# Depthwise convolution split between the vector engine and GpSimd, with the conv-norm output moved into a shared branch buffer

A Trainium2 kernel in Tile, reviewed for correctness before it was run.

## The reference

~~~python
import math
import jax, jax.numpy as jnp
from jax import lax
import numpy as np
D_MODEL = 1024
BATCH = 1
SEQ = 512
DEPTH = 1
EPS = 1e-6
CONV_CH = D_MODEL
CONV_K = 31
CONV_PAD = (CONV_K - 1) // 2
ATTN_HEADS = 8
ATTN_DH = 64
ATTN_QK = ATTN_HEADS * 2 * ATTN_DH
ATTN_V = ATTN_HEADS * 2 * ATTN_DH
Q_BLOCK = 128
SGU_WIDTH = D_MODEL
SGU_GROUPS = 8
SGU_GROUP_DIM = SGU_WIDTH // SGU_GROUPS
CHUNK = 128
N_BRANCH = 3
D_FF = 4 * D_MODEL
COL_SIZES = (CONV_CH, CONV_CH, ATTN_QK, ATTN_QK, ATTN_V, SGU_WIDTH, SGU_WIDTH, N_BRANCH * D_MODEL)
SPLITS = tuple(int(s) for s in np.cumsum(COL_SIZES)[:-1])
W_IN_COLS = int(sum(COL_SIZES))
kernel_name = "hybrid_conv_diffattn_sgu_encoder"
def rms_norm(x, g):
    xf = x.astype(jnp.float32)
    y = xf * lax.rsqrt(jnp.mean(xf * xf, axis=-1, keepdims=True) + EPS)
    return (y * g.astype(jnp.float32)).astype(x.dtype)
def layer_norm(x, g, b):
    xf = x.astype(jnp.float32)
    mu = jnp.mean(xf, axis=-1, keepdims=True)
    xc = xf - mu
    y = xc * lax.rsqrt(jnp.mean(xc * xc, axis=-1, keepdims=True) + EPS)
    return (y * g.astype(jnp.float32) + b.astype(jnp.float32)).astype(x.dtype)
def alibi_slopes(n_heads):
    return jnp.exp2(-8.0 * jnp.arange(1, n_heads + 1, dtype=jnp.float32) / n_heads)
def depthwise_conv(x, w, b):
    c = x.shape[-1]
    y = lax.conv_general_dilated(
        x, w[:, None, :].astype(x.dtype), window_strides=(1,),
        padding=[(CONV_PAD, CONV_PAD)],
        dimension_numbers=("NWC", "WIO", "NWC"), feature_group_count=c)
    return y + b.astype(x.dtype)
def diff_attention(q, k, v, lam, slopes):
    b, s = q.shape[0], q.shape[1]
    nb = s // Q_BLOCK
    scale = ATTN_DH ** -0.5
    pos = jnp.arange(s, dtype=jnp.float32)
    qb = q.reshape(b, nb, Q_BLOCK, ATTN_HEADS, 2, ATTN_DH).transpose(1, 0, 2, 3, 4, 5)
    qpos = pos.reshape(nb, Q_BLOCK)
    kf = k.astype(jnp.float32)
    vf = v.astype(jnp.float32)
    def block(args):
        qblk, tq = args
        sc = jnp.einsum("bqhjd,bkhjd->bhjqk", qblk.astype(jnp.float32), kf) * scale
        dist = jnp.abs(tq[:, None] - pos[None, :])
        sc = sc - slopes[None, :, None, None, None] * dist[None, None, None]
        p = jax.nn.softmax(sc, axis=-1)
        a = p[:, :, 0] - lam * p[:, :, 1]
        return jnp.einsum("bhqk,bkhe->bqhe", a, vf)
    o = lax.map(block, (qb, qpos))
    return o.transpose(1, 0, 2, 3, 4).reshape(b, s, ATTN_HEADS, 2 * ATTN_DH).astype(q.dtype)
def spatial_gating(u, v, w_s, b_s):
    b, s, _ = v.shape
    n = s // CHUNK
    vc = v.reshape(b, n, CHUNK, SGU_GROUPS, SGU_GROUP_DIM)
    mixed = jnp.einsum("gts,bnsgc->bntgc", w_s.astype(v.dtype), vc) + b_s.T.astype(v.dtype)[None, None, :, :, None]
    return u * mixed.reshape(b, s, SGU_WIDTH)
def setup_inputs(seed: int = 0) -> dict:
    key = jax.random.key(seed)
    ks = jax.random.split(key, 32)
    f32 = jnp.float32
    L, D = DEPTH, D_MODEL
    def nrm(k, shape, scale):
        return jax.random.normal(k, shape, f32) * scale
    def gain(k, shape):
        return 1.0 + 0.02 * jax.random.normal(k, shape, f32)
    return {
        "x": jax.random.normal(ks[0], (BATCH, SEQ, D), f32),
        "norm_mix_pre": gain(ks[1], (L, D)),
        "norm_mix_post": gain(ks[2], (L, D)),
        "w_in": nrm(ks[3], (L, D, W_IN_COLS), D ** -0.5),
        "b_gate": nrm(ks[4], (L, N_BRANCH * D), 0.02),
        "conv_w": nrm(ks[5], (L, CONV_K, CONV_CH), CONV_K ** -0.5),
        "conv_b": nrm(ks[6], (L, CONV_CH), 0.02),
        "conv_ln_g": gain(ks[7], (L, CONV_CH)),
        "conv_ln_b": nrm(ks[8], (L, CONV_CH), 0.02),
        "lam_q1": nrm(ks[9], (L, ATTN_DH), 0.1),
        "lam_k1": nrm(ks[10], (L, ATTN_DH), 0.1),
        "lam_q2": nrm(ks[11], (L, ATTN_DH), 0.1),
        "lam_k2": nrm(ks[12], (L, ATTN_DH), 0.1),
        "subln_g": gain(ks[13], (L, 2 * ATTN_DH)),
        "sgu_ln_g": gain(ks[14], (L, SGU_WIDTH)),
        "sgu_ln_b": nrm(ks[15], (L, SGU_WIDTH), 0.02),
        "sgu_w": nrm(ks[16], (L, SGU_GROUPS, CHUNK, CHUNK), CHUNK ** -0.5),
        "sgu_b": gain(ks[17], (L, SGU_GROUPS, CHUNK)),
        "w_proj_conv": nrm(ks[18], (L, CONV_CH, D), CONV_CH ** -0.5),
        "w_proj_attn": nrm(ks[19], (L, ATTN_V, D), ATTN_V ** -0.5),
        "w_proj_sgu": nrm(ks[20], (L, SGU_WIDTH, D), SGU_WIDTH ** -0.5),
        "w_out": nrm(ks[21], (L, D, D), D ** -0.5),
        "norm_ffn_pre": gain(ks[22], (L, D)),
        "norm_ffn_post": gain(ks[23], (L, D)),
        "w_ffn_up": nrm(ks[24], (L, D, D_FF), D ** -0.5),
        "w_ffn_down": nrm(ks[25], (L, D_FF, D), D_FF ** -0.5),
    }
def reference(x, norm_mix_pre, norm_mix_post, w_in, b_gate, conv_w, conv_b, conv_ln_g, conv_ln_b,
              lam_q1, lam_k1, lam_q2, lam_k2, subln_g, sgu_ln_g, sgu_ln_b, sgu_w, sgu_b,
              w_proj_conv, w_proj_attn, w_proj_sgu, w_out, norm_ffn_pre, norm_ffn_post,
              w_ffn_up, w_ffn_down):
    b, s, _ = x.shape
    slopes = alibi_slopes(ATTN_HEADS)
    for l in range(DEPTH):
        h = rms_norm(x, norm_mix_pre[l])
        z = h @ w_in[l]
        za, zb, q, k, v, su, sv, gl = jnp.split(z, SPLITS, axis=-1)
        a = za * jax.nn.sigmoid(zb)
        a = depthwise_conv(a, conv_w[l], conv_b[l])
        a = jax.nn.silu(layer_norm(a, conv_ln_g[l], conv_ln_b[l]))
        y_a = a @ w_proj_conv[l]
        lam_init = 0.8 - 0.6 * math.exp(-0.3 * l)
        lam = (jnp.exp(jnp.sum(lam_q1[l].astype(jnp.float32) * lam_k1[l].astype(jnp.float32)))
               - jnp.exp(jnp.sum(lam_q2[l].astype(jnp.float32) * lam_k2[l].astype(jnp.float32)))
               + lam_init)
        o = diff_attention(q.reshape(b, s, ATTN_HEADS, 2, ATTN_DH),
                           k.reshape(b, s, ATTN_HEADS, 2, ATTN_DH),
                           v.reshape(b, s, ATTN_HEADS, 2 * ATTN_DH), lam, slopes)
        o = rms_norm(o, subln_g[l]) * (1.0 - lam_init)
        y_b = o.reshape(b, s, ATTN_V) @ w_proj_attn[l]
        gu = jax.nn.gelu(su, approximate=False)
        gv = layer_norm(jax.nn.gelu(sv, approximate=False), sgu_ln_g[l], sgu_ln_b[l])
        y_c = spatial_gating(gu, gv, sgu_w[l], sgu_b[l]) @ w_proj_sgu[l]
        g_a, g_b, g_c = jnp.split(jax.nn.sigmoid(gl + b_gate[l]), N_BRANCH, axis=-1)
        mix = (g_a * y_a + g_b * y_b + g_c * y_c) @ w_out[l]
        x = x + rms_norm(mix, norm_mix_post[l])
        h = rms_norm(x, norm_ffn_pre[l])
        f = jnp.square(jax.nn.relu(h @ w_ffn_up[l])) @ w_ffn_down[l]
        x = x + rms_norm(f, norm_ffn_post[l])
    return x
_first_inputs = setup_inputs
def setup_inputs(seed=0):
    import zlib
    import numpy as np
    out = dict(_first_inputs(seed))
    spreads = {}
    factors = {'norm_mix_post': 3.738,
     'b_gate': 8.0,
     'conv_b': 4.414,
     'conv_ln_g': 39.144,
     'conv_ln_b': 41.32,
     'lam_q1': 34.571,
     'lam_k1': 51.145,
     'subln_g': 33.504,
     'sgu_ln_g': 43.593,
     'sgu_ln_b': 42.437,
     'sgu_b': 43.699,
     'norm_ffn_pre': 13.283,
     'norm_ffn_post': 18.311,
     'lam_q2': 8.0,
     'lam_k2': 8.0}
    for name, (base, spread) in spreads.items():
        noise = np.random.default_rng([zlib.crc32(name.encode()), seed]).standard_normal(out[name].shape)
        drawn = base * np.exp(spread * noise) if base else spread * noise
        out[name] = __import__('jax').numpy.asarray(drawn.astype(out[name].dtype))
    for name, factor in factors.items():
        out[name] = (out[name] * factor).astype(out[name].dtype)
    return out
_narrow_inputs = setup_inputs
def setup_inputs(seed=0):
    out = dict(_narrow_inputs(seed))
    wider = {'conv_ln_g': 5.14,
     'conv_ln_b': 5.11,
     'sgu_ln_g': 5.1,
     'sgu_ln_b': 5.1,
     'sgu_b': 5.11,
     'norm_ffn_post': 3.32}
    for name, times in wider.items():
        mean = out[name].mean()
        out[name] = (mean + times * (out[name] - mean)).astype(out[name].dtype)
    return out
_drawn_inputs = setup_inputs
def setup_inputs(seed=0):
    import zlib
    import numpy as np
    out = dict(_drawn_inputs(seed))
    spreads = {}
    factors = {}
    for name, (base, spread) in spreads.items():
        noise = np.random.default_rng([zlib.crc32(name.encode()), seed]).standard_normal(out[name].shape)
        drawn = base * np.exp(spread * noise) if base else spread * noise
        out[name] = __import__('jax').numpy.asarray(drawn.astype(out[name].dtype))
    for name, factor in factors.items():
        out[name] = (out[name] * factor).astype(out[name].dtype)
    return out
~~~

## The kernel before

This version passed the check below.

Parts that the change does not touch are left out, as marked.

~~~python
from contextlib import ExitStack
import concourse.bass as bass
import concourse.tile as tile
from concourse import mybir
from concourse.masks import make_identity
from concourse._compat import with_exitstack
F32 = mybir.dt.float32
F32R = mybir.dt.float32r
AF = mybir.ActivationFunctionType
ALU = mybir.AluOpType
AX = mybir.AxisListType
PSUM = bass.MemoryType.PSUM
DRAM = bass.MemoryType.DRAM
P = 128
S = 512
D = 1024
KT = D // P
TT = S // P
H = 8
DFF = 4096
FT = DFF // P
CK = 31
PAD = 15
EPS = 1e-6
LAM_INIT = 0.2
SCALE = 64 ** -0.5
BIG = 2.0 ** 64
LATE = {1: [2], 3: [3], 5: [4], 6: [5], 7: [6, 7]}
AHEAD = 5
CONVG = 11
NORM = 1
TURN = {(2, 2): 0, (3, 2): 1, 1: 2, 2: 3}
W0AT = 1
LOWP = 3000
SHIFT = 112
ZA, ZB, QO, KO, VO, SU, SV, GL = 0, 1024, 2048, 3072, 4096, 5120, 6144, 7168
@with_exitstack
def encoder_layer(ctx: ExitStack, tc: tile.TileContext, a: dict, out: bass.AP):
    nc = tc.nc
    vec, act, pool = nc.vector, nc.scalar, nc.gpsimd
    class pe:
        @staticmethod
# ... lines 43 to 47 left out
    def mk(name, bufs=1, **kw):
        return tc.tile_pool(name=name, bufs=bufs, reuse_waits="tile", **kw)
# ... lines 50 to 66 left out
    GLU_LATE = sum(len(l) for l in late.values())
    for c in range(KT - GLU_LATE):
        specs += [cols("w_in", ZB + c * P), cols("w_in", ZA + c * P)]
    def spec_v(pr):
        return [rows4("w_in", k, VO + pr * 256) for k in (0, 4)]
    def spec_qk(h):
        return [cols("w_in", QO + h * P), cols("w_in", KO + h * P)]
# ... lines 74 to 89 left out
    EARLY = 6
    specs += [cols("w_in", GL + n * P) for n in range(EARLY)]
    for n in range(KT):
        specs += [cols("w_in", GL + n * P)] if n >= EARLY else []
        specs += [cols("w_proj_conv", n * P)]
    xp = {"pool": None, "set": range(len(specs) + 4, len(specs) + 9)}
    for nh in range(2):
        specs += [rows("w_out", k, nh * 512) for k in range(0, KT, 2)]
    PLAIN = 4
    for n in range(PLAIN):
        specs += [cols("w_ffn_up", n * P)]
    def pad(stack, name, n):
        stack.enter_context(mk(name)).tile([P, n // 4], F32, tag=name, name=name)
# ... lines 103 to 106 left out
    def load_to(n):
        while len(loaded) < min(n, len(specs)):
            if len(loaded) in xp["set"] and xp["pool"] is None:
                break
            src = specs[len(loaded)]
            m = src.shape[2]
            raw = wp.tile([P, 1024], F32, tag="raw", bufs=3, name="w_raw")
            p, n_ = (xp["pool"], 5) if len(loaded) in xp["set"] else (wp, 3)
            hi = p.tile([P, 1024], F32R, tag="hi", bufs=n_, name="w_hi")
            lo = p.tile([P, 1024], F32R, tag="lo", bufs=n_, name="w_lo")
            nc.sync.dma_start(raw.rearrange("p (k c) -> p k c", c=m), src)
            act.activation(hi, raw, AF.Copy)
            vec.tensor_tensor(lo, raw, f32(hi[:, :]), op=ALU.subtract)
            loaded.append((hi.rearrange("p (k c) -> p k c", c=m), lo.rearrange("p (k c) -> p k c", c=m)))
    def take(m=1, ahead=2):
        i = taken[0]
# ... lines 123 to 127 left out
    hp = ctx.enter_context(mk("hp"))
    ps = {"pool": None, "a": 4, "b": 4}
    def banks(stack, na):
        ps.update(pool=stack.enter_context(mk(f"ps{na}", space=PSUM)), a=na, b=8 - na)
    def bank(tag):
        return ps["pool"].tile([P, 512], F32, tag=tag, bufs=ps[tag], name=f"ps_{tag}")
    ph = ExitStack()
    banks(ph, 4)
    ident = cp.tile([P, P], F32, tag="ident", name="ident")
    make_identity(nc, ident)
    eps_t = cp.tile([P, 1], F32, tag="eps", name="eps_t")
    pool.memset(eps_t, EPS)
    big = ExitStack()
    cq = big.enter_context(mk("cq"))
    eps_s = cq.tile([P, 1], F32, tag="epss", name="eps_s")
    pool.memset(eps_s, EPS * 2.0 ** -40)
    def bcast(p, tag, src, n):
        t = p.tile([P, n], F32, tag=tag, name=tag)
        pool.dma_start(t, src.partition_broadcast(P))
        return t
    def eps_with(p, ss, scale):
        e = p.tile([P, 1], F32, tag="rs_e", bufs=4, name="rs_e")
        vec.tensor_scalar(e, ss, scale, EPS, op0=ALU.mult, op1=ALU.add)
        return e
    def rstd_of(p, ss, scale, eps=EPS, eps_tile=None, n=1, steps=1):
        v = p.tile([P, n], F32, tag=f"rs_v{n}", bufs=4 if n == 1 else 1, name="rs_v")
        vec.tensor_scalar(v, ss, scale, eps, op0=ALU.mult, op1=ALU.add)
        s = p.tile([P, n], F32, tag=f"rs_s{n}", bufs=4 if n == 1 else 1, name="rs_s")
        act.activation(s, ss, AF.Sqrt, bias=eps_t if eps_tile is None else eps_tile, scale=scale)
        r = p.tile([P, n], F32, tag=f"rs_r{n}", bufs=4 if n == 1 else 1, name="rs_r")
        vec.reciprocal(r, s)
        for _ in range(steps):
            if n == 1:
                vec.scalar_tensor_tensor(s, v, r, r, op0=ALU.mult, op1=ALU.mult)
            else:
                vec.tensor_tensor(s, v, r, op=ALU.mult)
                vec.tensor_tensor(s, s, r, op=ALU.mult)
            vec.tensor_scalar(s, s, -0.5, 1.5, op0=ALU.mult, op1=ALU.add)
            vec.tensor_tensor(r, r, s, op=ALU.mult)
        return r
# ... lines 168 to 183 left out
    def unit_gen(b, w, mov, tk=slice(0, S)):
        for kt in range(KT):
            mm3(b, [t[:, kt] for t in w], [t[:, kt, tk] for t in mov], kt == 0, kt == KT - 1)
            yield
    def run(g):
        for _ in g:
# ... lines 190 to 192 left out
    def held(name, tag, dt, at=(0, 16)):
        return [hp.tile([P, KT // 2 * S + n], dt, tag=tag + h_, name=name)[:, o:o + KT // 2 * S]
# ... lines 195 to 208 left out
    with mk("p0") as p0:
        gpre = p0.tile([P, D], F32, tag="gpre", name="gpre")
        act.dma_start(gpre, a["norm_mix_pre"].partition_broadcast(P))
        warm = p0.tile([P, 1], F32, tag="warm", name="warm")
        act.activation(warm, eps_t, AF.Sqrt)
        zero = p0.tile([P, S], F32R, tag="zero", name="zero")
# ... lines 215 to 221 left out
        for t in range(TT):
            xx = p0.tile([P, D], F32, tag="xx", bufs=4, name="xx")
            nc.sync.dma_start(xx, x[t * P:(t + 1) * P, :])
            xt.append(xx)
            if t == W0AT:
                load_to(1)
        evac = {}
        def norm_x(t):
            sq = p0.tile([P, D], F32, tag="sq", bufs=2, name="sq")
            ss = p0.tile([P, 1], F32, tag="ss", bufs=4, name="ss")
            i = act.activation(sq, xt[t], AF.Square, accum_out=ss)
            if t > 1:
                tc.add_manual_dep(i.ins, evac[t - 2].name, mybir.DependencyInfo(
                    mybir.DependencyClass.NoSync, mybir.DependencyReason.DATA), reason="order")
            r = rstd_of(p0, ss, 1.0 / D)
            hs = p0.tile([P, D], F32, tag="hs", bufs=2, name="hs")
            vec.scalar_tensor_tensor(hs, xt[t], r, gpre, op0=ALU.mult, op1=ALU.mult)
            evac[t] = to_T(hs, hh, hl, t)
        hT = (hh, hl)
        norm_x(0)
        keep_warm(3)
        norm_x(1)
        keep_warm(2)
        first = take(3, 0)
        fb = [bank("a") for _ in first]
        for n, w in enumerate(first):
            if n == 0:
                for i, (sw, m) in enumerate(((0, 0), (1, 0), (0, 1))):
                    for kt in range(KT):
                        pe.matmul(fb[0][:, 0:256], w[sw][:, kt], hT[m][:, kt, 0:256], start=i + kt == 0,
                                  stop=(i, kt) == (2, KT - 1))
            else:
                run(unit_gen(fb[n][:, 0:256], w, hT, slice(0, 256)))
            if n < 2:
                norm_x(2 + n)
        for n, w in enumerate(first):
            run(unit_gen(fb[n][:, 256:512], w, hT, slice(256, 512)))
        rowsrc = [("conv_b", 8), ("conv_ln_g", 8), ("conv_ln_b", 8), ("b_gate", 24), ("subln_g", 1), ("sgu_b", 8)]
        prow = p0.tile([P, P], F32, tag="prow", name="prow")
        pool.memset(prow, 0.0)
        off, col = 0, {}
        for n, k in rowsrc:
            pool.dma_start(prow[off:off + k, :], a[n].rearrange("(r c) -> r c", c=P) if len(a[n].shape) == 1 else a[n])
            col[n] = off
            off += k
        cw = p0.tile([32, D], F32, tag="cw", name="cw")
        pool.memset(cw, 0.0)
        pool.dma_start(cw[0:CK, :], a["conv_w"])
        pcol = cq.tile([P, P], F32, tag="pcol", name="pcol")
        b = bank("b")
        pe.transpose(b[:, 0:P], prow, ident)
        for c in range(KT):
            pe.transpose(b[:, P + c * 32:P + (c + 1) * 32], cw[:, c * P:(c + 1) * P], ident[0:32, 0:32])
        vec.tensor_copy(pcol, b[:, 0:P])
        convw = cq.tile([P, KT, 32], F32, tag="convw", name="convw")
        vec.tensor_copy(convw, b[:, P:P + KT * 32].rearrange("p (k j) -> p k j", j=32))
        def pc(n, i=0):
            return pcol[:, col[n] + i:col[n] + i + 1]
        sub08 = cq.tile([P, 1], F32, tag="sub08", name="sub08")
        vec.tensor_scalar(sub08, pc("subln_g"), 1.0 - LAM_INIT, None, op0=ALU.mult)
    pad(big, "pad2", 160)
    cvp = big.enter_context(mk("cvp"))
    apad = cvp.tile([P, KT, S + 2 * PAD], F32, tag="apad", name="apad")
    pool.memset(apad[:, :, 0:PAD], 0.0)
    pool.memset(apad[:, :, PAD + S:], 0.0)
    pad(big, "pad3", 64)
    mixp = big.enter_context(mk("mixp"))
    def conv_taps():
        for c in range(KT):
            acc = cvp.tile([P, S], F32, tag="acc", name="acc")
            vec.tensor_scalar(acc, apad[:, c, CK - 1:CK - 1 + S], convw[:, c, CK - 1:CK], pc("conv_b", c),
                              op0=ALU.mult, op1=ALU.add)
            yield
            for j in range(CK - 2, -1, -1):
                o = acc if j else apad[:, c, 0:S]
                vec.scalar_tensor_tensor(o, apad[:, c, j:j + S], convw[:, c, j:j + 1], acc,
                                         op0=ALU.mult, op1=ALU.add)
                yield
    taps = conv_taps()
    def conv(n, behind):
        with tc.issue_after(behind.ins):
            keep = tc.cur_priority
            tc.cur_priority = keep + LOWP
            for _ in range(n):
                next(taps, None)
            tc.cur_priority = keep + (tc.cur_priority - keep - LOWP)
    att = ExitStack()
    ap_ = att.enter_context(mk("att"))
    def glu_gate(bb, p):
        sg = p.tile([P, S], F32, tag="e", bufs=4, name="sg")
        act.activation(sg, bb, AF.Sigmoid)
        return sg
    def glu_out(c, ba, sg):
        conv(CONVG, vec.tensor_tensor(apad[:, c, PAD:PAD + S], ba, sg, op=ALU.mult))
    def glu(c, p):
        wb, wa = take(2)
        bb = bank("a")
        yield from unit_gen(bb, wb, hT)
        sg = glu_gate(bb, p)
        ba = bank("a")
        yield from unit_gen(ba, wa, hT)
        glu_out(c, ba, sg)
    glu_out(0, fb[1], glu_gate(fb[0], ap_))
    sg1 = glu_gate(fb[2], ap_)
    (w,) = take(1)
    b = bank("a")
    unit(b, w, hT)
    glu_out(1, b, sg1)
    for c in range(2, KT - GLU_LATE):
        run(glu(c, ap_))
    lam2 = []
    for i in (1, 2):
        lq = bcast(ap_, f"lq{i}", a[f"lam_q{i}"], 64)
        lk = bcast(ap_, f"lk{i}", a[f"lam_k{i}"], 64)
        pr = ap_.tile([P, 64], F32, tag="lpr", name="lpr")
        sm = cq.tile([P, 1], F32, tag=f"lsm{i}", name="lsm")
        vec.tensor_tensor(pr, lq, lk, op=ALU.mult)
        vec.reduce_sum(sm, pr, axis=AX.X)
        e = cq.tile([P, 1], F32, tag=f"le{i}", name="le")
        act.activation(e, sm, AF.Exp)
        lam2.append(e)
    nlam = cq.tile([P, 1], F32, tag="nlam", name="nlam")
    vec.tensor_tensor(nlam, lam2[1], lam2[0], op=ALU.subtract)
    vec.tensor_scalar(nlam, nlam, -LAM_INIT, None, op0=ALU.add)
    dist = ap_.tile([P, 896], F32, tag="dist", bufs=2, name="dist")
    pool.iota(dist, [[-1, 896]], base=384, channel_multiplier=1, allow_small_or_imprecise_dtypes=True)
    al = ap_.tile([P, 896], F32, tag="dist", bufs=2, name="al")
    vec.scalar_tensor_tensor(al, dist, -1.0, dist, op0=ALU.mult, op1=ALU.max)
    ob = mixp.tile([P, TT, H, P], F32, tag="mix", name="ob")
    oss = cq.tile([P, TT, H], F32, tag="oss", name="oss")
    ph.close()
    ph = ExitStack()
    banks(ph, 4)
    def proj_qk(h, got):
        wq, wk = take(2)
        bq = bank("a")
        yield from unit_gen(bq, wq, hT)
        qh = ap_.tile([P, 2, S], F32R, tag="qh", bufs=2, name="qh")
        ql = ap_.tile([P, 2, S], F32R, tag="ql", bufs=2, name="ql")
        for j, (s0, s1) in enumerate(((0, 64), (64, 0))):
            src = bq[s0:s0 + 64, :]
            hi, lo = qh[s0:s0 + 64, j], ql[s0:s0 + 64, j]
            act.activation(hi, src, AF.Copy, scale=-SCALE)
            vec.scalar_tensor_tensor(lo, src, -SCALE, f32(hi), op0=ALU.mult, op1=ALU.subtract)
            nc.sync.dma_start(f32(qh[s1:s1 + 64, j]), f32(qh[s0:s0 + 64, j]))
            nc.sync.dma_start(f32(ql[s1:s1 + 64, j]), f32(ql[s0:s0 + 64, j]))
        bk = bank("a")
        yield from unit_gen(bk, wk, hT)
        kk = ap_.tile([P, 2, S], F32R, tag="kk", bufs=2, name="kk")
        for j, (s0, s1) in enumerate(((0, 64), (64, 0))):
# ... lines 372 to 375 left out
    def proj_v(pr, got):
        w0, w1 = take(2)
        vh = ap_.tile([P, TT, 256], F32R, tag="vh", bufs=2, name="vh")
        vl = ap_.tile([P, TT, 256], F32R, tag="vl", bufs=2, name="vl")
        for t in range(TT):
            b = bank("a")
            tk = slice(t * P, (t + 1) * P)
            for kt in range(KT):
                mm3(b[:, 0:256], (hh[:, kt, tk], hl[:, kt, tk]), [w[:, kt % 4] for w in (w0, w1)[kt // 4]],
                    kt == 0, kt == KT - 1)
                if kt % 2:
                    yield
            split_psum(vh[:, t], vl[:, t], b[:, 0:256])
        got["v", pr] = vh, vl
    state = {"al": al}
    def head(h, got):
        qh, ql, kk = got["qk", h]
        nal = ap_.tile([P, 896], F32, tag="dist", bufs=2, name="al")
        act.activation(nal, state["al"], AF.Copy, scale=0.5)
        state["al"] = nal
        ath = ap_.tile([P, TT, S], F32R, tag="ath", bufs=1, name="ath")
        atl = ap_.tile([P, TT, S], F32R, tag="atl", bufs=1, name="atl")
        ats = {}
        def scores(q):
            tk = slice(q * P, (q + 1) * P)
            ex = []
            for j in range(2):
# ... lines 403 to 405 left out
                m = ap_.tile([P, 1], F32, tag="m", bufs=6, name="m")
                vec.tensor_tensor_reduce(b, b, nal[:, 384 - q * P:896 - q * P], 1.0, 3.0e38,
                                         ALU.add, ALU.min, m)
                e = ap_.tile([P, S], F32, tag="e", bufs=4, name="e")
                l = ap_.tile([P, 1], F32, tag="l", bufs=6, name="l")
                act.activation(e, b, AF.Exp, bias=m, scale=-1.0, accum_out=l)
                r = ap_.tile([P, 1], F32, tag="r", bufs=6, name="r")
                vec.reciprocal(r, l)
                ex.append((e, r))
            c1 = ap_.tile([P, 1], F32, tag="c1", bufs=4, name="c1")
            vec.tensor_tensor(c1, ex[1][1], nlam, op=ALU.mult)
            at = ap_.tile([P, S], F32, tag="at", bufs=4, name="at")
            act.activation(at, ex[0][0], AF.Copy, scale=ex[0][1])
            vec.scalar_tensor_tensor(at, ex[1][0], c1, at, op0=ALU.mult, op1=ALU.add)
            ats[q] = at
        def turn(q):
# ... lines 422 to 426 left out
        for step, q in ((scores, 0), (scores, 1), (scores, 2), (scores, 3), (turn, 0), (turn, 1), (turn, 2),
                        (turn, 3)):
            step(q)
            yield
        vh, vl = got["v", h // 2]
        b = bank("b")
# ... lines 433 to 435 left out
        oT = ap_.tile([P, S], F32, tag="oT", bufs=2, name="oT")
        act.activation(oT, b, AF.Copy)
        yield
        b = bank("b")
        for q in range(TT):
            pe.transpose(b[:, q * P:(q + 1) * P], oT[:, q * P:(q + 1) * P], ident)
        junk = ap_.tile([P, P], F32, tag="junk", bufs=2, name="junk")
# ... lines 443 to 445 left out
    def chain(*gens):
        for g in gens:
            yield from g
    got = {}
    run(proj_v(0, got))
    run(proj_qk(0, got))
    fills, quota = [], []
    for h in range(H):
        n = 0
        if h + 1 < H:
            fills.append(proj_qk(h + 1, got))
            n += 2 * KT
        if h % 2 == 0 and h + 2 < H:
            fills.append(proj_v(h // 2 + 1, got))
            n += 2 * KT
        for c in late[h]:
            fills.append(glu(c, ap_))
            n += 2 * KT
        quota.append(n)
    fill = chain(*fills)
    STEPS = 9
    def go(n):
        for _ in range(n):
            next(fill, None)
    go(AHEAD)
    for h in range(H):
# ... lines 472 to 480 left out
    banks(ph, 4)
    brp = big.enter_context(mk("brp"))
    sgs = ExitStack()
    sp = sgs.enter_context(mk("sgu"))
    sg_g = bcast(sp, "sg_g", a["sgu_ln_g"], D)
    sg_b = bcast(sp, "sg_b", a["sgu_ln_b"], D)
    gv = [sp.tile([P, D], F32, tag="gv", bufs=4, name="gv") for _ in range(TT)]
    def sv_half(nh, ws, tag):
        bs = [bank(tag) for _ in range(TT)]
        for i, w in enumerate(ws):
            for t in range(TT):
                tk = slice(t * P, (t + 1) * P)
                for k in range(2):
                    kt = 2 * i + k
                    mm3(bs[t], (hh[:, kt, tk], hl[:, kt, tk]), [x_[:, k] for x_ in w], kt == 0, kt == KT - 1)
                yield
        for t in range(TT):
            act.activation(gv[t][:, nh * 512:(nh + 1) * 512], bs[t], AF.Gelu)
# ... lines 499 to 501 left out
    fin = cq.tile([P, TT * H], F32, tag="fin", name="fin")
    vec.tensor_scalar(fin, oss2, 2.0 ** 88, 2.0 ** -20, op0=ALU.is_lt, op1=ALU.mult)
    vec.tensor_tensor(orr, orr, fin, op=ALU.mult)
    bh = brp.tile([P, KT, S], F32R, tag="bh", name="bh")
    bl = brp.tile([P, KT, S], F32R, tag="bl", name="bl")
    fill = sv_half(1, take(4), "b")
    for h in range(H):
# ... lines 509 to 511 left out
        for q in range(TT):
            vec.tensor_scalar(ob[:, q, h], ob[:, q, h], orr[:, q * H + h:q * H + h + 1], None, op0=ALU.mult)
            pe.transpose(b[:, q * P:(q + 1) * P], ob[:, q, h], ident)
        act.activation(bh[:, h], b, AF.Copy, scale=sub08)
        vec.scalar_tensor_tensor(bl[:, h], b, sub08, f32(bh[:, h]), op0=ALU.mult, op1=ALU.subtract)
    run(fill)
    gvh = sp.tile([P, TT, D], F32R, tag="gvh", name="gvh")
    gvl = sp.tile([P, TT, D], F32R, tag="gvl", name="gvl")
    def ln_stats(p, parts):
        st = p.tile([P, 2, 6], F32, tag="st", bufs=4, name="st")
        for i, s in enumerate(parts):
            vec.bn_stats(st[:, i], s)
        mv = p.tile([P, 2], F32, tag="mv", bufs=4, name="mv")
        vec.bn_aggr(mv, st)
        r = rstd_of(p, mv[:, 1:2], 1.0)
        nb = p.tile([P, 1], F32, tag="nb", bufs=4, name="nb")
        vec.scalar_tensor_tensor(nb, mv[:, 0:1], -1.0, r, op0=ALU.mult, op1=ALU.mult)
        return mv, r, nb
    def gv_norm(t):
        mv, r, nb = ln_stats(sp, [gv[t][:, 0:512], gv[t][:, 512:1024]])
        act.activation(gv[t], gv[t], AF.Identity, bias=nb, scale=r)
        vec.tensor_tensor(gv[t], gv[t], sg_g, op=ALU.mult)
        vec.tensor_tensor(gv[t], gv[t], sg_b, op=ALU.add)
        act.activation(gvh[:, t], gv[t], AF.Copy)
        vec.tensor_tensor(gvl[:, t], gv[t], f32(gvh[:, t]), op=ALU.subtract)
    mix = mixp.tile([P, KT, S], F32, tag="mix", name="mix")
    def gate(p, wg, bri, n, tag="g", bufs=3):
        bg = bank("a")
        unit(bg, wg, hT)
        g = p.tile([P, S], F32, tag=tag, bufs=bufs, name="g")
        act.activation(g, bg, AF.Sigmoid, bias=pc("b_gate", bri * KT + n))
        return g
    def merge(p, name, mov, bri, first=False, last=None, hook=None, early=()):
        for n in range(KT):
            if n < len(early):
# ... lines 547 to 557 left out
            else:
                vec.tensor_tensor(g, bp, g, op=ALU.mult)
                done = vec.tensor_tensor(mix[:, n], mix[:, n], g, op=ALU.add)
            if hook:
                hook(n, done)
# ... lines 563 to 566 left out
    def beside_attn(n, i):
        if n < TT:
            gv_norm(n)
            conv(5, i)
        else:
            conv(14, i)
        if n == TT:
            wraw = sp.tile([P, D], F32, tag="gv", bufs=4, name="wraw")
            pool.dma_start(wraw.rearrange("p (g s) -> p g s", s=P), a["sgu_w"].rearrange("g t s -> t g s"))
            ws_t["raw"] = wraw
        if n == 6:
            turn_ws()
    def turn_ws():
        wraw = ws_t["raw"]
        wsh = sp.tile([P, KT, P], F32R, tag="gv", bufs=4, name="wsh")
        wsl = sp.tile([P, KT, P], F32R, tag="gv", bufs=4, name="wsl")
        for half in range(2):
            b = bank("b")
            for j in range(4):
                g = half * 4 + j
                pe.transpose(b[:, j * P:(j + 1) * P], wraw[:, g * P:(g + 1) * P], ident)
            split_psum(wsh[:, half * 4:half * 4 + 4], wsl[:, half * 4:half * 4 + 4],
                       b.rearrange("p (k t) -> p k t", t=P))
        ws_t["s"] = wsh, wsl
    merge(sp, "w_proj_attn", (bh, bl), 1, first=True, hook=beside_attn)
    wsh, wsl = ws_t["s"]
    sh = brp.tile([P, KT, S], F32R, tag="bh", name="sh")
    sl = brp.tile([P, KT, S], F32R, tag="bl", name="sl")
    for g in range(KT):
        (w,) = take(1)
        gc = slice(g * P, (g + 1) * P)
        b = bank("b")
        mm3(b, (wsh[:, g], wsl[:, g]), (gvh[:, :, gc], gvl[:, :, gc]), True, True)
        mx = sp.tile([P, S], F32, tag="g", bufs=3, name="mx")
        act.activation(mx, b, AF.Identity, bias=pc("sgu_b", g))
        bu = bank("a")
        unit(bu, w, hT)
        gu = sp.tile([P, S], F32, tag="g", bufs=3, name="gu")
        act.activation(gu, bu, AF.Gelu)
        b2 = bank("b")
        for n in range(TT):
            pe.transpose(b2[:, n * P:(n + 1) * P], mx[:, n * P:(n + 1) * P], ident)
        vec.tensor_tensor(gu, b2, gu, op=ALU.mult)
        act.activation(sh[:, g], gu, AF.Copy)
        conv(3, vec.tensor_tensor(sl[:, g], gu, f32(sh[:, g]), op=ALU.subtract))
    sgs.close()
    c3 = ExitStack()
    p3 = c3.enter_context(mk("p3"))
    ch = p3.tile([P, KT, S], F32R, tag="ch", name="ch")
    cl = p3.tile([P, KT, S], F32R, tag="cl", name="cl")
    ys = []
    def conv_norm(t):
        bs = [bank("b") for _ in range(2)]
        for c in range(KT):
            pe.transpose(bs[c // 4][:, (c % 4) * P:(c % 4 + 1) * P], apad[:, c, t * P:(t + 1) * P], ident)
        mv, r, nb = ln_stats(p3, bs)
        y = p3.tile([P, D], F32, tag="y", bufs=4, name="y")
        for i in range(2):
            act.activation(y[:, i * 512:(i + 1) * 512], bs[i], AF.Identity, bias=nb, scale=r)
        ys.append(y)
    def conv_silu(c):
        b = bank("b")
        for t in range(TT):
            pe.transpose(b[:, t * P:(t + 1) * P], ys[t][:, c * P:(c + 1) * P], ident)
        f = p3.tile([P, S], F32, tag="g", bufs=3, name="f")
        act.activation(f, b, AF.Silu, bias=pc("conv_ln_b", c), scale=pc("conv_ln_g", c))
        act.activation(ch[:, c], f, AF.Copy)
        vec.tensor_tensor(cl[:, c], f, f32(ch[:, c]), op=ALU.subtract)
    merge(p3, "w_proj_sgu", (sh, sl), 2, hook=lambda n, i: conv(9 if n < KT - 1 else KT * CK, i))
    ga = []
    for n in range(EARLY):
        (wg,) = take(1)
        ga.append(gate(p3, wg, 0, n, "ga", EARLY))
        if NORM <= n < NORM + 2:
            conv_norm(2 * (n - NORM))
            conv_norm(2 * (n - NORM) + 1)
        elif NORM + 2 <= n < NORM + 4:
            for c in range(4 * (n - NORM) - 8, 4 * (n - NORM) - 4):
                conv_silu(c)
    mh = brp.tile([P, KT, S], F32R, tag="bh", name="mh")
    ml = brp.tile([P, KT, S], F32R, tag="bl", name="ml")
    merge(p3, "w_proj_conv", (ch, cl), 0, last=(mh, ml), early=ga)
    c3.close()
    dp = ctx.enter_context(mk("dp", space=DRAM))
    x1d = dp.tile([S, D], F32, name="x1d")
    h2h = KOf(held("h2h", "hh", F32R, (SHIFT, 0)))
    h2l = KOf(held("h2l", "hl", F32R, (SHIFT, 0)))
    with mk("p4") as p4:
        xp["pool"] = p4
        gpost = bcast(p4, "gpost", a["norm_mix_post"], D)
        gpre2 = bcast(p4, "gpre2", a["norm_ffn_pre"], D)
        xr = mixp.tile([P, TT, D], F32, tag="mix", name="xr")
        pool.dma_start(xr, x.rearrange("(t p) c -> p t c", p=P))
        wk = cvp.tile([P, TT, D], F32, tag="apad", name="wk")
        ws = take(4)
        b0 = [bank("a") for _ in range(TT)]
        b1 = [bank("b") for _ in range(TT)]
        def out_mm(bs, t, i, w):
            tk = slice(t * P, (t + 1) * P)
            for k in range(2):
                kt = 2 * i + k
                mm3(bs[t], (mh[:, kt, tk], ml[:, kt, tk]), [x_[:, k] for x_ in w], kt == 0, kt == KT - 1)
        for i, w in enumerate(ws):
            for t in range(TT):
                out_mm(b0, t, i, w)
        ws = take(4)
        h2s = []
        for t in range(TT):
            for i in range(4):
                out_mm(b1, t, i, ws[i])
                if (t, i) in TURN:
                    to_T(h2s[TURN[t, i]], h2h, h2l, TURN[t, i])
            ss = p4.tile([P, 2], F32, tag="ss", bufs=4, name="ss")
            u, jk = wk[:, t], p4.tile([P, D], F32, tag="jk", bufs=3, name="jk")
# ... lines 681 to 684 left out
            for i, bs in enumerate((b0, b1)):
                hf = slice(i * 512, (i + 1) * 512)
                vec.tensor_tensor(u[:, hf], bs[t], gpost[:, hf], op=ALU.mult)
            vec.scalar_tensor_tensor(u, u, r, xr[:, t], op0=ALU.mult, op1=ALU.add)
            nc.sync.dma_start(x1d[t * P:(t + 1) * P, :], u)
            s2 = p4.tile([P, 1], F32, tag="s2", bufs=4, name="s2")
            act.activation(jk, u, AF.Square, accum_out=s2)
            r2 = rstd_of(p4, s2, 1.0 / D)
            vec.scalar_tensor_tensor(jk, u, r2, gpre2, op0=ALU.mult, op1=ALU.mult)
            h2s.append(jk)
        early = take(4)
        eb = [bank("a") for _ in early]
# ... lines 697 to 704 left out
    f = fp.tile([P, FT, S], F32, tag="f", name="f")
    blocks = {}
    def load_block(q, name):
        if q < FT // 4:
            i, j = int(name[0]) - 1, int(name[1]) - 1
            p, tag, n_ = (wp, "raw", 3) if name == "12" else (fp, "aq", 6)
            t = p.tile([P, 1024], F32, tag=tag, bufs=n_, name="w_raw")
# ... lines 712 to 714 left out
    def snap(src, t=None):
        if t is None:
            t = fp.tile([P, S], F32, tag="sn", bufs=4, name="snap")
# ... lines 718 to 721 left out
    fp.tile([P, S], F32, tag="sn", bufs=4, name="snap")
    fp.tile([P, S], F32, tag="r", bufs=2, name="r")
    ring = fp.tile([P, 8 * 1024 + P], F32R, tag="ring", name="ring")
# ... lines 725 to 735 left out
    def plain_out(n):
        r = fp.tile([P, S], F32, tag="r", bufs=2, name="r")
# ... lines 738 to 743 left out
    for i in range(8):
        sums.append(f[:, 16 + 2 * i:18 + 2 * i].rearrange("p n s -> p (n s)"))
    def q4(t):
        return t.rearrange("p (k s) -> p k s", s=256)
    B = {}
# ... lines 749 to 751 left out
    T = {}
    def block(j, k):
        h_, l_ = quarter(j, (t1, t2)[k])
        order(vec.tensor_tensor(q4(B[j, k]), f32(h_), f32(l_), op=ALU.add))
    def side(i):
        if i in (0, 3):
# ... lines 758 to 767 left out
    def w_sum(q, i):
        g = lambda n: blocks[q, n]
        if i == 2:
            blocks[q, "x"] = wp.tile([P, 1024], F32, tag="raw", bufs=3, name="w_sum")
            order(vec.tensor_tensor(g("x"), g("21"), g("22"), op=ALU.add))
        elif i in (3, 4):
            order(vec.tensor_tensor(g("x"), g("x"), g("11" if i == 3 else "12"), op=ALU.add))
        elif i == 6:
            order(vec.tensor_tensor(g("21"), g("21"), g("11"), op=ALU.add))
    def w_hi(q, i):
        hi = wp.tile([P, 1024], F32R, tag="hi", bufs=3, name="w_hi")
        lo = wp.tile([P, 1024], F32R, tag="lo", bufs=3, name="w_lo")
# ... lines 780 to 797 left out
    def plus(ps_, t):
        r = fp.tile([P, S], F32, tag="r", bufs=2, name="r")
        order(vec.tensor_tensor(r, ps_, t, op=ALU.add))
        return r
    ORDER = ("p1", "p5", "p6", "p2", "p7", "p4", "p3")
    seq = [("p1", i) for i in range(4)] + [(1, 0), (1, 1)]
    units = iter(range(2, 8))
    for p_ in ("p5", "p6", "p2", "p7"):
        for i in range(4):
            seq.append((p_, i))
            if i % 2 and p_ != "p2":
                seq.append((1, next(units)))
    units = iter(range(5))
    for p_ in ("p4", "p3"):
        for i in range(4):
            seq.append((p_, i))
            if i % 2:
                seq.append((2, next(units)))
    seq += [(2, 4), (2, 5), (2, 6), (2, 7)]
    A_OF = {"p1": (1, 1), "p2": (1, 2), "p3": (1, 2), "p4": (2, 2), "p5": (2, 1), "p6": (2, 1), "p7": (1, 1)}
    B_OF = {"p1": [], "p2": [(2, 1)], "p3": [(2, 2)], "p4": [(2, 1)], "p5": [], "p6": [], "p7": []}
# ... lines 819 to 828 left out
    def top_up():
        while todo and len(raws) < 3:
            t = wp.tile([P, 1024], F32, tag="raw", bufs=3, name="w_raw")
            nc.sync.dma_start(t.rearrange("p (k c) -> p k c", c=512), todo.pop(0))
            raws.append(t)
    sums2 = {}
    def sum_at(n, i):
        return sums2[n, i // 2][:, (i % 2) * 1024:(i % 2 + 1) * 1024]
    def load_sum(n, i):
        if i % 2 == 0:
            sums2[n, i // 2] = hp.tile([P, KT // 2 * S + (16 if i else 112)], F32,
# ... lines 840 to 842 left out
    def add_sum(n, i):
        pool.dma_start(sum_at(n, i).rearrange("p (k c) -> p k c", c=512), rows("w_ffn_down", 2 * i, 512),
                       accum_op=ALU.add)
    fparts, wparts = {}, {}
    plain_f = []
    def f_prep(step):
        p_, i = step
        if p_ in A_OF:
# ... lines 851 to 856 left out
            elif p_ == "p6":
                vec.tensor_tensor(fa(2, 1, h_), fa(2, 2, h_), fa(1, 1, h_), op=ALU.subtract)
            elif p_ == "p3":
                vec.tensor_tensor(fa(1, 2, h_), fa(1, 2, h_), fa(2, 1, h_), op=ALU.subtract)
            n = 2 * ORDER.index(p_) + h_
# ... lines 862 to 872 left out
        vec.tensor_tensor(lo, src, f32(hi), op=ALU.subtract)
        fparts[step if p_ not in A_OF else (p_, i // 2, "f")] = hi, lo
    def w_prep(step):
        p_, i = step
        top_up()
        mine = [raws.pop(0) for _ in w_raws(step)]
        if p_ in ("p1", "p5", "p6", "p4"):
            src = sum_at("t1", i)
            if p_ in ("p6", "p4"):
                vec.tensor_tensor(src, src, mine[0] if mine else sum_at("t3", i), op=ALU.add)
        else:
            src = sum_at("t3", i) if p_ == "p7" else mine[0]
        hi = wp.tile([P, 1024], F32R, tag="hi", bufs=3, name="w_hi")
        lo = wp.tile([P, 1024], F32R, tag="lo", bufs=3, name="w_lo")
# ... lines 887 to 948 left out
    for q in range(1, FT // 4):
# ... lines 950 to 961 left out
        ahead(0)
        ba = bank("a")
        product(ba, q, 0, quarter(0, t1), True)
        if q == FT // 4 - 1:
            for i in range(2):
                load_sum("t1", i)
        s1 = snap(ba)
        behind(0)
        ahead(1)
# ... lines 971 to 981 left out
        ahead(3)
        product(ba, q, 3, T[1], False)
        sv = snap(ba)
        behind(3)
        load_block(q + 1, "22")
# ... lines 987 to 989 left out
        if q == FT // 4 - 1:
# ... lines 991 to 994 left out
            plain_f += [fp.tile([P, 1024], F32R, tag="aq", bufs=6, name="f_part") for _ in range(4)]
# ... lines 996 to 1001 left out
        ahead(6)
        product(ba, q, 6, T[3], False)
        f_out(c2, t1, plus(ba, sc), -1.0)
        f_out(c2, t2, plus(ba, se), -1.0)
    ss = cp.tile([P, TT, 2], F32, tag="fss", name="fss")
    es = []
    bd = [bank("a") for _ in range(2)]
    be = [bank("b") for _ in range(2)]
    ba = [bank("a") for _ in range(2)]
    bc = [bank("b") for _ in range(2)]
    BANKS = {"p1": bd, "p2": bd, "p5": be, "p3": be, "p6": ba, "p7": ba, "p4": bc, 1: bd + bc, 2: be + ba}
    begun = set()
    def mm(step, t):
# ... lines 1015 to 1017 left out
        key = (id(b), p_ == 2)
        start = (p_ == 2 and t > 1 and key not in begun) or not any(k[0] == id(b) for k in begun)
        begun.add(key)
        for k in range(2):
            if p_ in A_OF:
# ... lines 1023 to 1029 left out
    def finish(nh, t, xs=None):
        hf = slice(nh * 512, (nh + 1) * 512)
        src = BANKS[nh + 1][t]
        jk = fp.tile([P, S], F32, tag="r", bufs=2, name="jk")
# ... lines 1034 to 1039 left out
        if nh == 0:
            es.append(eps_with(cp, ss[:, t, 0:1], 1.0 / D))
            return
        r = rstd_of(cp, ss[:, t, 1:2], 1.0 / D, es[t], es[t])
        for e, i in ((nc.sync, 0), (act, 1)):
            hf = slice(i * 512, (i + 1) * 512)
            vec.scalar_tensor_tensor(us[t // 2][:, t % 2, hf], us[t // 2][:, t % 2, hf], r, xs[t // 2][:, t % 2, hf], op0=ALU.mult, op1=ALU.add)
            e.dma_start(out[t * P:(t + 1) * P, hf], us[t // 2][:, t % 2, hf])
    TAIL = 3
    s1 = e_ = v6 = w7 = None
    for n, step in enumerate(seq[:-TAIL]):
        late = step in (("p1", 3), ("p5", 3), ("p6", 3), ("p7", 3))
        if not late:
            prep(n + 2)
        p_, i = step
# ... lines 1055 to 1060 left out
        elif step == ("p6", 3):
            v6 = fp.tile([P, 2, S], F32, tag="aq", bufs=6, name="v6")
            for t in range(2):
                snap(ba[t], v6[:, t])
                vec.tensor_tensor(v6[:, t], v6[:, t], s1[t], op=ALU.subtract)
                fix[1, t] = v6[:, t], ALU.add
        elif step == ("p7", 3):
            w7 = fp.tile([P, 2, S], F32, tag="aq", bufs=6, name="w7")
            for t in range(2):
                snap(ba[t], w7[:, t])
                vec.tensor_tensor(w7[:, t], w7[:, t], s1[t], op=ALU.subtract)
                fix[0, 2 + t] = w7[:, t], ALU.subtract
                vec.tensor_tensor(e_[t], e_[t], w7[:, t], op=ALU.add)
                fix[1, 2 + t] = e_[t], ALU.add
        elif step == (1, 7):
            us = [t.rearrange("p (t c) -> p t c", c=D) for t in held("us", "hl", F32)]
            for t in range(2):
                finish(0, t)
        elif step == ("p4", 3):
            xs = [t.rearrange("p (t c) -> p t c", c=D) for t in held("xs", "hh", F32)]
            for h_, t in enumerate(xs):
                pool.dma_start(t, x1d[h_ * 256:(h_ + 1) * 256, :].rearrange("(t p) c -> p t c", p=P))
            for t in range(2, TT):
                finish(0, t)
# ... lines 1085 to 1092 left out
_INS = ["x", "norm_mix_pre", "norm_mix_post", "w_in", "b_gate", "conv_w", "conv_b", "conv_ln_g", "conv_ln_b",
# ... lines 1094 to 1096 left out
def build(arrays):
# ... lines 1098 to 1100 left out
    for n in _INS:
        a = arrays[f"in_{n}_dram"]
        args[n] = nc.dram_tensor(f"in_{n}_dram", a.shape, mybir.dt.from_np(a.dtype), kind="ExternalInput").ap()
    out = nc.dram_tensor("out_0_dram", (S, D), F32, kind="ExternalOutput").ap()
# ... lines 1105 to 1107 left out
def kernel(**inputs):
    import numpy as np
    from concourse.bass_utils import run_bass_kernel_spmd
    arrays = {f"in_{n}_dram": np.ascontiguousarray(np.asarray(inputs[n])[0]) for n in _INS}
    nc = build(arrays)
# ... lines 1113 to 1115 left out
~~~

## The change

The 31-tap depthwise convolution currently runs entirely on the vector engine and competes with the rest of its work. The change gives the odd channel tiles to GpSimd, which runs each tap as a multiply followed by an add, and leaves the even tiles on the existing low-priority vector stream. The GpSimd accumulator and product tiles need 4 KiB more per partition. To make room, the four normalised conv tiles become one tile in the `bh` slot of `brp`, which is free between `sh` and `mh`.

~~~diff
--- before.py
+++ after.py
@@ -285,19 +285,31 @@
     pool.memset(apad[:, :, 0:PAD], 0.0)
     pool.memset(apad[:, :, PAD + S:], 0.0)
     pad(big, "pad3", 64)
     mixp = big.enter_context(mk("mixp"))
+    POOLED = (1, 3, 5, 7)
+    def tile_taps(c):
+        acc = cvp.tile([P, S], F32, tag="acc", name="acc")
+        vec.tensor_scalar(acc, apad[:, c, CK - 1:CK - 1 + S], convw[:, c, CK - 1:CK], pc("conv_b", c),
+                          op0=ALU.mult, op1=ALU.add)
+        yield
+        for j in range(CK - 2, -1, -1):
+            o = acc if j else apad[:, c, 0:S]
+            vec.scalar_tensor_tensor(o, apad[:, c, j:j + S], convw[:, c, j:j + 1], acc,
+                                     op0=ALU.mult, op1=ALU.add)
+            yield
+    def pool_taps(c):
+        acc = cvp.tile([P, S], F32, tag="pacc", name="acc")
+        pool.tensor_scalar(acc, apad[:, c, CK - 1:CK - 1 + S], convw[:, c, CK - 1:CK], pc("conv_b", c),
+                           op0=ALU.mult, op1=ALU.add)
+        for j in range(CK - 2, -1, -1):
+            pr = cvp.tile([P, S], F32, tag="ppr", name="pr")
+            pool.tensor_scalar(pr, apad[:, c, j:j + S], convw[:, c, j:j + 1], None, op0=ALU.mult)
+            pool.tensor_tensor(acc if j else apad[:, c, 0:S], acc, pr, op=ALU.add)
     def conv_taps():
         for c in range(KT):
-            acc = cvp.tile([P, S], F32, tag="acc", name="acc")
-            vec.tensor_scalar(acc, apad[:, c, CK - 1:CK - 1 + S], convw[:, c, CK - 1:CK], pc("conv_b", c),
-                              op0=ALU.mult, op1=ALU.add)
-            yield
-            for j in range(CK - 2, -1, -1):
-                o = acc if j else apad[:, c, 0:S]
-                vec.scalar_tensor_tensor(o, apad[:, c, j:j + S], convw[:, c, j:j + 1], acc,
-                                         op0=ALU.mult, op1=ALU.add)
-                yield
+            if c not in POOLED:
+                yield from tile_taps(c)
     taps = conv_taps()
     def conv(n, behind):
         with tc.issue_after(behind.ins):
             keep = tc.cur_priority
@@ -311,9 +323,12 @@
         sg = p.tile([P, S], F32, tag="e", bufs=4, name="sg")
         act.activation(sg, bb, AF.Sigmoid)
         return sg
     def glu_out(c, ba, sg):
-        conv(CONVG, vec.tensor_tensor(apad[:, c, PAD:PAD + S], ba, sg, op=ALU.mult))
+        i = vec.tensor_tensor(apad[:, c, PAD:PAD + S], ba, sg, op=ALU.mult)
+        if c in POOLED:
+            pool_taps(c)
+        conv(CONVG, i)
     def glu(c, p):
         wb, wa = take(2)
         bb = bank("a")
         yield from unit_gen(bb, wb, hT)
@@ -619,12 +634,14 @@
         bs = [bank("b") for _ in range(2)]
         for c in range(KT):
             pe.transpose(bs[c // 4][:, (c % 4) * P:(c % 4 + 1) * P], apad[:, c, t * P:(t + 1) * P], ident)
         mv, r, nb = ln_stats(p3, bs)
-        y = p3.tile([P, D], F32, tag="y", bufs=4, name="y")
+        if not ys:
+            yt = brp.tile([P, TT, D], F32, tag="bh", name="y")
+            ys.extend(yt[:, t_] for t_ in range(TT))
+        y = ys[t]
         for i in range(2):
             act.activation(y[:, i * 512:(i + 1) * 512], bs[i], AF.Identity, bias=nb, scale=r)
-        ys.append(y)
     def conv_silu(c):
         b = bank("b")
         for t in range(TT):
             pe.transpose(b[:, t * P:(t + 1) * P], ys[t][:, c * P:(c + 1) * P], ident)
~~~

## The check

The check is the build for the chip, then a run in the instruction-level simulator with its race detector on. The run must end, and the outputs must be finite and agree with the reference within bounds. The ways it can end:

A. it passes
B. a data race: two accesses to the same memory (SBUF, PSUM or DRAM) that nothing orders, a PSUM bank conflict among them
C. a semaphore race: a wait that different increments can meet, or an increment or clear that is not ordered with a wait and can change what the wait sees
D. deadlock or hang: instructions wait on each other for ever, whether the build finds the cycle, the simulator stops, or the run times out
E. NaN or inf turns up in an output or on the way
F. wrong values: finite, but they differ from the reference by more than the check allows
G. a read of memory that was never written or still holds another tile's data, or an access out of bounds
H. the build refuses the kernel: no space, an operand or instruction that the hardware rules do not allow, or a check of the builder such as low-precision accumulation
I. the chip stops the program with an error

## The review, before the run

**SBUF space (the main risk).** `cvp` gains `pacc` and `ppr`, 2048 B each, and stays open until `big` closes. The phases above `mixp` compare as follows.
- The old `p3` phase held `brp` 32768, `ch`+`cl`+`y` 49152, `g` 6144 and `ga` 12288. That is 100352 B plus small statistics tiles.
- The new `p3` phase drops 16384 and gains 4096, so it shrinks.
- The new `sgu` phase holds 4096, `brp` 32768, `sg_g`+`sg_b` 8192, `gv`+`gvh`+`gvl` 49152 and `g` 6144. That is 100352 B, exactly the old peak, with the same `ln_stats` tiles.
- The attention phase is about 88 KB plus 4096, which is below the peak.
- The `p4` phase is 4096 + 32768 + 61440 = 98304 B, also below it.

The old peak built, so the new one should too. The doubt is whether the hidden code for `orr` takes 384 B from `sp` rather than `cq`. By estimate the total is near 211.5 KB against about 212,800 B usable (the Trainium skill's SBUF page gives about 208 KiB), so even that should fit.

**Slot `bh` (one buffer).** The first-write order is `bh`, `sh`, `y`, `mh`.
- `y` is first written by the `AF.Identity` activation in `conv_norm(0)`. That call is traced after `merge(p3, "w_proj_sgu", (sh, sl), 2, ...)`, the last reader of `sh`.
- `mh` is first written in the `w_proj_conv` merge. The last reads of `y` are the transposes in `conv_silu(7)`, traced at `n == 4` of the gate loop, before that merge.
- While waiting for `sh`, `conv_norm(0)` and `conv_norm(1)` can hold all four "b" banks. The merge itself takes only "a" banks, so no cycle forms.
- The sizes match: `[P, TT, D]` F32 and `[P, KT, S]` F32R are both 16384 B. Mixed dtypes in one tag already occur in `gv`.

**Tap stream against apad writes.** The generator now covers tiles 0, 2, 4 and 6, so it reaches later tiles sooner. A tap traced before its `glu_out` would read unwritten `apad`.
- With `CONVG = 11`, tile 2 starts at tap index 31. It is reached in `glu_out(2)`, which traces indices 22 to 32 after its own multiply.
- Tile 4 starts at index 62 and is reached in `glu_out(5)`, after `glu_out(4)`.
- `glu_out(7)` ends at 88 taps. Tile 6 starts at index 93, so it is traced after every GLU.
- The later `conv` calls exhaust the 124 taps well before `conv_norm`. Empty `conv` blocks are harmless: the old counts reached 251 against 248, so an empty block already occurred at the last merge step.

**GpSimd taps.** `pool_taps(c)` is traced after `i` writes `apad[:, c, PAD:PAD + S]`, so the cross-engine read is a tracked dependency.
- `pacc` and `ppr` have one slot each. They are written and read only by GpSimd, in trace order, and each channel is traced whole.
- Slices run from `j` to `j + 512` with `j` at most 30, ending at 542 = S + 2·PAD. The padding is memset to zero.
- The `j == 0` add overwrites `apad[:, c, 0:S]` only after the product has read it. Tile orders the PE transposes after that write.
- Every operand is in SBUF, so the GpSimd ban on PSUM in the Trainium skill's PSUM page is respected. The two pointer scalars, `convw` and `pc("conv_b", c)`, are both fp32.
- These are elementwise operations on the same partitions, so no GpSimd core reads another core's output.

**Other ordering.** `pool_taps` sits outside `tc.issue_after`, and `conv(CONVG, i)` still receives the vector instruction. DMAs issued from the GpSimd queue may be delayed, which costs only time.

**Numerics.** Bias, tap order and fp32 accumulation are unchanged; only a possible intermediate rounding differs. `y` holds the same values as before.

**Views.** `yt[:, t_]` is sliced again as `y[:, ...]`, the same pattern as `u = wk[:, t]` followed by `u[:, hf]`.

Least trust goes to the SBUF total in the `sgu` phase, then to the build's acceptance of GpSimd `tensor_scalar` with two pointer scalars.

A 80%, B 2%, C 1%, D 4%, E 1%, F 2%, G 2%, H 7%, I 1%.

Forecast: A.

## The result

The version passed the check. It also gave the right result on a Trainium2 chip.

## An earlier try

An earlier version of this change was refused by the build:

~~~text
ValueError: I-530: Engine Pool is invalid for TensorScalarPtr instruction. Must be DVE. A scalar_tensor_tensor runs only on the Vector engine (DVE), and the compiler refuses the program. Use nc.vector.scalar_tensor_tensor
  line 336, in encoder_layer: glu_out(1, b, sg1)
  line 321, in glu_out: run(tile_taps(c, pool, "pacc"))
  line 189, in run: for _ in g:
  line 297, in tile_taps: eng.scalar_tensor_tensor(o, apad[:, c, j:j + S], convw[:, c, j:j + 1], acc,
~~~

From that version to this one:

~~~diff
--- before.py
+++ after.py
@@ -281,50 +281,58 @@
         vec.tensor_scalar(sub08, pc("subln_g"), 1.0 - LAM_INIT, None, op0=ALU.mult)
     pad(big, "pad2", 160)
     cvp = big.enter_context(mk("cvp"))
     apad = cvp.tile([P, KT, S + 2 * PAD], F32, tag="apad", name="apad")
     pool.memset(apad[:, :, 0:PAD], 0.0)
     pool.memset(apad[:, :, PAD + S:], 0.0)
     pad(big, "pad3", 64)
     mixp = big.enter_context(mk("mixp"))
     POOLED = (1, 3, 5, 7)
-    def tile_taps(c, eng, tag):
-        acc = cvp.tile([P, S], F32, tag=tag, name="acc")
-        eng.tensor_scalar(acc, apad[:, c, CK - 1:CK - 1 + S], convw[:, c, CK - 1:CK], pc("conv_b", c),
+    def tile_taps(c):
+        acc = cvp.tile([P, S], F32, tag="acc", name="acc")
+        vec.tensor_scalar(acc, apad[:, c, CK - 1:CK - 1 + S], convw[:, c, CK - 1:CK], pc("conv_b", c),
                           op0=ALU.mult, op1=ALU.add)
         yield
         for j in range(CK - 2, -1, -1):
             o = acc if j else apad[:, c, 0:S]
-            eng.scalar_tensor_tensor(o, apad[:, c, j:j + S], convw[:, c, j:j + 1], acc,
+            vec.scalar_tensor_tensor(o, apad[:, c, j:j + S], convw[:, c, j:j + 1], acc,
                                      op0=ALU.mult, op1=ALU.add)
             yield
+    def pool_taps(c):
+        acc = cvp.tile([P, S], F32, tag="pacc", name="acc")
+        pool.tensor_scalar(acc, apad[:, c, CK - 1:CK - 1 + S], convw[:, c, CK - 1:CK], pc("conv_b", c),
+                           op0=ALU.mult, op1=ALU.add)
+        for j in range(CK - 2, -1, -1):
+            pr = cvp.tile([P, S], F32, tag="ppr", name="pr")
+            pool.tensor_scalar(pr, apad[:, c, j:j + S], convw[:, c, j:j + 1], None, op0=ALU.mult)
+            pool.tensor_tensor(acc if j else apad[:, c, 0:S], acc, pr, op=ALU.add)
     def conv_taps():
         for c in range(KT):
             if c not in POOLED:
-                yield from tile_taps(c, vec, "acc")
+                yield from tile_taps(c)
     taps = conv_taps()
     def conv(n, behind):
         with tc.issue_after(behind.ins):
             keep = tc.cur_priority
             tc.cur_priority = keep + LOWP
             for _ in range(n):
                 next(taps, None)
             tc.cur_priority = keep + (tc.cur_priority - keep - LOWP)
     att = ExitStack()
     ap_ = att.enter_context(mk("att"))
     def glu_gate(bb, p):
         sg = p.tile([P, S], F32, tag="e", bufs=4, name="sg")
         act.activation(sg, bb, AF.Sigmoid)
         return sg
     def glu_out(c, ba, sg):
         i = vec.tensor_tensor(apad[:, c, PAD:PAD + S], ba, sg, op=ALU.mult)
         if c in POOLED:
-            run(tile_taps(c, pool, "pacc"))
+            pool_taps(c)
         conv(CONVG, i)
     def glu(c, p):
         wb, wa = take(2)
         bb = bank("a")
         yield from unit_gen(bb, wb, hT)
         sg = glu_gate(bb, p)
         ba = bank("a")
         yield from unit_gen(ba, wa, hT)
         glu_out(c, ba, sg)
@@ -622,19 +630,20 @@
     ch = p3.tile([P, KT, S], F32R, tag="ch", name="ch")
     cl = p3.tile([P, KT, S], F32R, tag="cl", name="cl")
     ys = []
     def conv_norm(t):
         bs = [bank("b") for _ in range(2)]
         for c in range(KT):
             pe.transpose(bs[c // 4][:, (c % 4) * P:(c % 4 + 1) * P], apad[:, c, t * P:(t + 1) * P], ident)
         mv, r, nb = ln_stats(p3, bs)
         if not ys:
-            ys.extend(brp.tile([P, TT, D], F32, tag="bh", name="y")[:, t_] for t_ in range(TT))
+            yt = brp.tile([P, TT, D], F32, tag="bh", name="y")
+            ys.extend(yt[:, t_] for t_ in range(TT))
         y = ys[t]
         for i in range(2):
             act.activation(y[:, i * 512:(i + 1) * 512], bs[i], AF.Identity, bias=nb, scale=r)
     def conv_silu(c):
         b = bank("b")
         for t in range(TT):
             pe.transpose(b[:, t * P:(t + 1) * P], ys[t][:, c * P:(c + 1) * P], ident)
         f = p3.tile([P, S], F32, tag="g", bufs=3, name="f")
         act.activation(f, b, AF.Silu, bias=pc("conv_ln_b", c), scale=pc("conv_ln_g", c))
~~~

## Which parts matter

Each of these was run through the same check:

- the change without its part at lines 315 to 315 (from `conv(CONVG, vec.tensor_tensor(apad[:, c, PAD:PAD + S], ba, sg, op=ALU.`) of the kernel before: gave wrong values ("output 0 (1, 512, 1024): relative error 5.092e-01 (under 2e-2 is asked for); farthest at (0, 297, 316): 17.559446334838867 for -33.74340057373047")
- the change without its part at lines 623 to 626 (from `y = p3.tile([P, D], F32, tag="y", bufs=4, name="y")`) of the kernel before: was refused by the build ("ValueError: Not enough space for pool "p3" with 66.875 kb per partition, max_allocated=0 in MemoryType.SB. There was 63.46875 kb per partition left /   Pool allocated at kernel.py:629 /   line 1127, in kernel: nc = build(arrays)")

## Why

**SBUF space decides the y move.** The run without the edit in `conv_norm` was refused: pool `p3` wanted 66.875 kb and 63.46875 kb were left, which is 3.40625 kb short. The two new GpSimd tiles, `pacc` and `ppr`, take 2 KB each in `cvp`, which is still open at that point. Without them 67.46875 kb would have been left, so the old kernel fitted with only 0.59375 kb to spare. Moving `y` (4 × 4 KB) into the `bh` slot lowers `p3` to about 50.9 kb. The `sgu` pool sits at the same depth, since `sgs.close()` comes directly before `p3` opens, and its large tiles add up to 62 KB. It is now the tight phase of those above `mixp`, and the build accepted it.

**The `bh` slot.** The slot passes through `bh`, `sh`, `y` and `mh` in code order.
- The last reads of `sh` are in `merge(p3, "w_proj_sgu", (sh, sl), 2, ...)`.
- `y` is first written in `conv_norm(0)`, at gate trip n = 1.
- The last reads of `y` are in `conv_silu(7)`, at trip n = 4.
- `mh` is written only in the following `w_proj_conv` merge.

The four lifetimes do not overlap, so each release precedes the next first write.

**One tile, not four.** The earlier try called `brp.tile(...)` inside the generator expression, making four tiles for one slot. There `conv_norm(0)` would write the first tile, the holder. Later in the code `conv_norm(1)` would need the slot for the second tile, as the waiter. The first tile is released only after the transposes of `conv_silu(7)`, still later in the code. Those come behind transposes of `conv_silu(0)` that read the second tile, and four "b" banks cannot hold all eight `conv_silu` outputs open. That would probably deadlock; it was not run, because the build refused that version earlier, in `glu_out(1, ...)`. The line `yt = brp.tile(...)` followed by four views removes the problem.

**Engine choice.** The earlier try placed `scalar_tensor_tensor` on GpSimd and was refused with I-530. `pool_taps` splits each tap into `tensor_scalar` and `tensor_tensor`. Its opening `tensor_scalar` with two pointer scalars had already been traced on GpSimd in the earlier try: the error came one step later in the same generator.

**Each channel exactly once.** `if c not in POOLED` drops the odd tiles from the vector stream, and `if c in POOLED: pool_taps(c)` restores them. With the `glu_out` edit left out, the odd tiles stay unconvolved. The run then gave finite, wrong values with relative error 5.092e-01. They are finite because `apad` is still fully written by the GLU and the padding memsets.

**Taps after their input.** Tile 2 now starts at tap 31, tile 4 at 62 and tile 6 at 93.
- With `CONVG = 11`, `glu_out(1)` ends after 22 taps, `glu_out(3)` after 44 and `glu_out(5)` after 66, so none reads ahead.
- The bound on `CONVG` fell from 31 to 15. A value of 16 would trace tap 31 inside `glu_out(1)`, before tile 2 exists (not run).
- The remaining 36 taps are traced by trip n = 5 of the attention merge, long before `conv_norm`.

**Within GpSimd.** `pacc` and `ppr` have one slot each and only GpSimd touches them. The final write to `apad[:, c, 0:S]` follows the last product that reads it, and Tile orders the later transposes behind it.

The evidence does not settle whether the change makes the kernel faster, nor the exact spare space in the `sgu` phase.

## On a chip

The chip run is reported as giving the right result, so correctness is closed for that run; nothing shown gives a time. The Trainium skill's SBUF page says that a VectorE instruction with two SBUF inputs contends with a GpSimd instruction that reads SBUF, and both tap streams are full of such instructions, so the gain in time stays open.

## The review in hindsight

The forecast was right, and the step that decided it was the phase-by-phase SBUF count. The review set the old `p3` pool at 49152 + 6144 + 12288 B, which is 66 KB plus small tiles; the tool message gives 66.875 kb. It concluded that `p3` "drops 16384 and gains 4096, so it shrinks", and that `sgu` becomes the tight phase of those above `mixp`. The refused run is consistent with both statements.

The `bh` lifetime order and the tap indices (31, 62, 93 against `CONVG = 11`) were worked out with numbers and hold. The review kept some doubt about `tensor_scalar` with two pointer scalars on GpSimd, which was reasonable from the code alone; the pass closes it.

One small gap remains. The review did not say in words that the skip in `conv_taps` and the call in `glu_out` must cover the same channels. One of the runs with a part left out shows that this pair carries the result.

## What to carry to other kernels

When work moves to another engine, count the new scratch tiles in every pool phase that is open at the same time: here 4 KB was enough to refuse a pool that had about 0.6 KB to spare. Check that each instruction exists on the new engine, since `scalar_tensor_tensor` was refused on GpSimd while `tensor_scalar` and `tensor_tensor` were accepted. When a work list is split, check that the skip and its replacement cover the same items, because dropping one side gave finite wrong values and no error.
